# A change to a kernel

A Trainium2 kernel in raw Bass. Each change is traced through the code before it is run; then its result is given, and at the end why.

## The inputs

From the reference program:

~~~python
D_MODEL = 1024
BATCH = 1
SEQ = 512
DEPTH = 2
HEAD_DIM = 64
N_HEADS = 16
DIL_WINDOWS = (128, 512, 2048)
DIL_RATES = (1, 4, 16)
N_DIL = 3
N_KV_HEADS = 2
CMP_STRIDE = 16
CMP_LEN = 32
CMP_HIDDEN = 128
SEL_BLOCK = 64
N_SELECT = 16
SLIDE_WINDOW = 512
D_FF = 2816
Q_BLOCK = 128
ROPE_THETA = 10000.0
EPS = 1e-6
DEPTH_2 = 1
D_MIX = D_MODEL
D_LRU = D_MIX // 2
D_CONV = D_MIX - D_LRU
LRU_HEADS = 8
LRU_HEAD_DIM = D_LRU // LRU_HEADS
LRU_CONV_WIDTH = 4
LRU_C = 8.0
LRU_A_MIN = 0.9
LRU_A_MAX = 0.999
CONV_GROUPS = 8
CONV_GROUP_DIM = D_CONV // CONV_GROUPS
CONF_KERNEL = 31
PEER_HEADS = 8
PEER_N_KEYS = 128
PEER_N_EXPERTS = PEER_N_KEYS ** 2
PEER_D_QUERY = 256
PEER_HALF = PEER_D_QUERY // 2
PEER_TOPK = 16
PEER_BLOCK = 128
_drawn_inputs = setup_inputs
def setup_inputs(seed=0):
    out = dict(first_inputs(seed))
    for name, value in second_inputs(seed + 1).items():
        if name != "x":
            out[name + "_2"] = value
    return out
def setup_inputs(seed=0):
    import zlib
    import numpy as np
    out = dict(_drawn_inputs(seed))
    spreads = {}
    factors = {'a_q_gain': 6.881,
     'a_k_gain': 7.149,
     'kv_norm_g': 4.644,
     'kv_k_gain': 8.0,
     'b_q_gain': 8.0,
     'lru_b_rg_2': 36.591,
     'lru_b_ig_2': 7.661,
     'conf_norm_g_2': 13.964,
     'conf_norm_b_2': 15.289,
     'beta_lru_2': 17.473,
     'beta_conv_2': 18.682,
     'ffn_norm_g_2': 15.642,
     'final_norm_g_2': 8.694,
     'mix_norm_g_2': 2.744}
    for name, (base, spread) in spreads.items():
        noise = np.random.default_rng([zlib.crc32(name.encode()), seed]).standard_normal(out[name].shape)
        drawn = base * np.exp(spread * noise) if base else spread * noise
        out[name] = __import__('jax').numpy.asarray(drawn.astype(out[name].dtype))
    for name, factor in factors.items():
        out[name] = (out[name] * factor).astype(out[name].dtype)
    return out
~~~

## The kernel

This version passes the check below. Parts that the changes do not touch are left out, as marked.

~~~python
import concourse.bass as bass
import numpy as np
from concourse import mybir
from contextlib import ExitStack
F32 = mybir.dt.float32
F32R = mybir.dt.float32r
BF16 = mybir.dt.bfloat16
U32 = mybir.dt.uint32
ALU = mybir.AluOpType
ACT = mybir.ActivationFunctionType
AX = mybir.AxisListType
P = 128
T = 512
D = 1024
KT = D // P
DFF = 2816
FT = DFF // P
HD = 64
NH = 16
# ... lines 20 to 30 left out
COLS = dict(norm_g=48, b_ada=160, kv_g=8, mix_g=8, lconv_w=16, lconv_b=4, b_rg=8, b_ig=8, lam=8,
# ... lines 32 to 39 left out
def scratch(k, ctx, name, shape, dt=F32):
    k.made += 1
    return ctx.enter_context(k.nc.sbuf_tensor(f"{name}_{k.made}", shape, dt))
# ... lines 43 to 63 left out
def split_hi(k, i, c):
    if isinstance(i, int) and i * 2 + c >= N_SLABS:
        return
    k.nc.scalar.wait_ge(k.raw_in[c % 2], 16 * (i + c // 2 + 1))
    k.nc.scalar.wait_ge(k.slab_used, 2 * i + c + 1)
    k.nc.scalar.activation(k.whi[:, c % 2, :], k.raw[:, c % 2, :], ACT.Copy).then_inc(k.hi_in, 1)
def split_lo(k, i, c):
    if isinstance(i, int) and i * 2 + c >= N_SLABS:
        return
    nc = k.nc
    nc.vector.wait_ge(k.hi_in, 2 * i + c + 1)
    nc.vector.tensor_tensor(k.wlo[:, c % 2, :], k.raw[:, c % 2, :], k.whi[:, c % 2, :].bitcast(F32),
                            ALU.subtract).then_inc(k.raw_free, 1)
# ... lines 77 to 80 left out
def slab_ready(k, i, c):
    k.nc.tensor.wait_ge(k.raw_free, 2 * i + c + 3)
def mm3(k, out, slot, col, rhs_hi, rhs_lo, start, stop, m=P):
    mm = k.nc.tensor.matmul
    hi, lo = k.whi[:, slot, col:col + m], k.wlo[:, slot, col:col + m]
    mm(out, hi, rhs_hi, start=start, stop=False)
    mm(out, hi, rhs_lo, start=False, stop=False)
    return mm(out, lo, rhs_hi, start=False, stop=stop)
def mm3_moving(k, out, x_hi, x_lo, slot, col, n, start, stop):
    mm = k.nc.tensor.matmul
    hi, lo = k.whi[:, slot, col:col + n], k.wlo[:, slot, col:col + n]
    mm(out, x_hi, hi, start=start, stop=False)
    mm(out, x_hi, lo, start=False, stop=False)
    return mm(out, x_lo, hi, start=False, stop=stop)
# ... lines 95 to 97 left out
class Ada:
# ... lines 99 to 117 left out
    def credit(self, ve):
        ve.sem_inc(self.s["used"], self.ring)
    def add(self, i, m):
        k, ve = self.k, self.k.nc.vector
        ve.wait_ge(self.slot_in[m % self.ring], 16 * (4 * i + self.loaded + m // self.ring + 1))
        slot = self.slots[m % self.ring]
        ve.scalar_tensor_tensor(slot, slot, 1.0, self.c, ALU.mult, ALU.mult,
                                accum_out=k.mod[:, bass.ds(16 * i + m + 8 * self.base, 1)]).then_inc(self.s["used"], 1)
    def columns(self, i, half):
        k, ve = self.k, self.k.nc.vector
        ve.wait_ge(self.s["used"], 16 * i + 8 * half + 8 + self.ring)
        at = bass.ds(16 * i + 8 * (half + self.base), KT)
# ... lines 130 to 132 left out
    def gains(self, groups):
        k, ve = self.k, self.k.nc.vector
# ... lines 135 to 148 left out
        ins.then_inc(self.s["cols"], 1)
def stage_init(k, d):
    nc = k.nc
    with ExitStack() as ctx:
# ... lines 153 to 157 left out
        def _(sp):
            sp.dma_start(k.h[:], d["x"]).then_inc(const, 16)
            sp.dma_start(k.cols[:], d["cols"]).then_inc(par_in, 16)
            sp.dma_start(k.ident[:], d["ident"]).then_inc(const, 16)
            sp.wait_ge(const, 32)
            sp.sem_inc(k.n["h"], KT)
# ... lines 164 to 180 left out
        def _(pe):
            pe.sem_inc(k.slab_used, 2)
# ... lines 183 to 186 left out
        def _(ve):
            ve.sem_inc(k.raw_free, 2)
# ... lines 189 to 205 left out
SUM_BANK = 7
def norm_square(k, act, n, t, ring, total=None):
# ... lines 208 to 213 left out
    k.nc.scalar.activation(total if total is not None and n == 0 else ring[:, n % 2, :], k.h[:, t, :], ACT.Square)\
        .then_inc(k.n["sq"], 1)
def norm_add(k, ve, n, ring, total):
    ve.wait_ge(k.n["sq"], KT * k.norms + n + 1)
# ... lines 218 to 222 left out
        k.nc.tensor.matmul(bank(k, b), x, w, start=True, stop=True)
def norm_total(k, pe, total, rb=SUM_BANK):
# ... lines 225 to 229 left out
        last = k.nc.tensor.matmul(bank(k, SUM_BANK, 1, b), total[:, b * P:(b + 1) * P], k.ones[:, 0:1],
                                  start=b == 0, stop=b == NB - 1)
# ... lines 232 to 234 left out
def norm_sum(k, pe, n, ring):
    pe.wait_ge(k.n["sq"], KT * k.norms + n + 1)
    for b in range(NB):
        last = k.nc.tensor.matmul(bank(k, SUM_BANK, 1, b), ring[:, n % 2, b * P:(b + 1) * P], k.ones[:, 0:1],
                                  start=n == 0 and b == 0, stop=n == KT - 1 and b == NB - 1)
    last.then_inc(k.n["summed"], 1)
def norm_warm(k, act):
    k.nc.scalar.activation(k.r4[:, 2, 0:1], k.ident[:, 0:1], ACT.Sqrt)
def norm_std(k, act):
    act.wait_ge(k.n["summed"], KT * k.norms + KT)
    k.nc.scalar.activation(k.r4[:, 0, :], bank(k, SUM_BANK, NB), ACT.Sqrt, scale=1.0 / D, bias=k.eps[:, 0:1])\
# ... lines 246 to 250 left out
    V = k.nc.vector
    ve.wait_ge(k.n["std"], k.norms + 1)
    V.reciprocal(k.r4[:, 1, :], k.r4[:, 0, :]).then_inc(k.n["r4"], 1)
def norm_spread(k, pe, rb, norms):
    pe.wait_ge(k.n["r4"], norms)
    for b in range(NB):
# ... lines 257 to 299 stand in the diff
def mm3_tile_moving(k, pe, t, outs, slot, c, n):
    mm = k.nc.tensor.matmul
    pe.wait_ge(k.n["hi"], KT * k.heads + t + 1)
    for r, out in enumerate(outs):
        x = k.xh[:, t, r * P:(r + 1) * P]
        mm(out, x, k.whi[:, slot, c:c + n], start=t == 0, stop=False)
        mm(out, x, k.wlo[:, slot, c:c + n], start=False, stop=False)
    norm_tile(k, pe, t)
    for r, out in enumerate(outs):
        last = mm(out, k.xl[:, t, r * P:(r + 1) * P], k.whi[:, slot, c:c + n], start=False, stop=t == KT - 1)
    return last
def stage_ffn(k, name, norm, gate, d=None, ada_base=None):
# ... lines 312 to 316 left out
    with ExitStack() as ctx:
        hh = scratch(k, ctx, "hid_hi", [P, FT, T], F32R)
        hl = scratch(k, ctx, "hid_lo", [P, FT, T], F32R)
        sil = scratch(k, ctx, "silu", [P, 2, T], F32)
# ... lines 321 to 344 left out
        def _(act):
            def up(i, c, it):
                act.wait_ge(k.slab_used, 2 * i + f + c + 3)
                act.wait_ge(hid_lo, 2 * i + c + 1)
                nc.scalar.activation(sil[:, c % 2, :], bank(k, c % 2), ACT.Silu).then_inc(silu_ready, 1)
                act.wait_ge(prod_ready, 2 * i + c + 3)
# ... lines 351 to 357 stand in the diff
            two_step(act, n_out - 1, lambda i, c: split_hi(k, i, c), f + n_in + 2)
            norm_warm(k, act)
            for n, m in enumerate(LAST):
                norm_square(k, act, n, m, sil, total)
            if f > 0:
                split_hi(k, 0, f + n_in + n_out + 1)
            norm_std(k, act)
        @blk.vector
        def _(ve):
            ve.sem_inc(prod_ready, 2)
            ve.sem_inc(hid_lo, 2)
            if ada:
                ada.credit(ve)
            def up(i, c, it):
# ... lines 372 to 376 left out
                nc.vector.tensor_tensor(sil[:, c % 2, :], sil[:, c % 2, :], bank(k, 2 + c % 2),
                                        ALU.mult).then_inc(prod_ready, 1)
                ve.wait_ge(hid_hi, 2 * i + c + 1)
                nc.vector.tensor_tensor(hl[:, bass.ds(2 * i + c, 1), :], sil[:, c % 2:c % 2 + 1, :],
                                        hh[:, bass.ds(2 * i + c, 1), :].bitcast(F32), ALU.subtract).then_inc(hid_lo, 1)
# ... lines 382 to 388 stand in the diff
            if ada:
                ada.gains(6)
            two_step(ve, n_out - 1, lambda i, c: split_lo(k, i, c), f + n_in + 2)
            if ada:
                ve.wait_ge(ada.s["cols"], 1)
            for n, m in enumerate(LAST):
                if n < KT - 1:
                    ve.wait_ge(y_ready, n + 1)
                else:
                    ve.wait_ge(k.slab_used, f + n_in + n_out + 2)
                nc.vector.scalar_tensor_tensor(k.h[:, m, :], bank(k, m), gate[:, m:m + 1], k.h[:, m, :],
                                               ALU.mult, ALU.add).then_inc(k.n["h"], 1)
                if n > 1:
                    norm_add(k, ve, n - 1, sil, total)
            norm_add(k, ve, KT - 1, sil, total)
            norm_rinv(k, ve)
            if name in ("ffn01", "ffn11"):
                split_lo(k, 0, f + n_in + n_out + 1)
        @blk.tensor
        def _(pe):
            def up(i, c, it, first=False):
                slab_ready(k, i, f + c)
                pe.wait_ge(prod_ready, 2 * i + c + 1)
                for kt in range(KT if first else 0):
                    last = mm3_tile(k, pe, kt, [bank(k, c % 2), bank(k, 2 + c % 2)], (f + c) % 2,
                                    [kt * 256, kt * 256 + P])
                for half in range(0 if first else 2):
                    for kt in range(KT):
# ... lines 417 to 427 stand in the diff
                    up(3 * i + 3, c, i + 1)
            for c in range(18, n_in):
                up(0, c, None)
            def down(i, c, first=False, last_one=False):
                slab_ready(k, i, f + n_in + c)
                for n, m in enumerate((4, 5, 6, 7, 0, 1, 2, 3) if first else LAST if last_one else range(KT)):
# ... lines 434 to 444 left out
                    if last_one:
                        last.then_inc(y_ready if n < KT - 1 else k.slab_used, 1)
                if last_one:
                    norm_total(k, pe, total)
                else:
                    last.then_inc(k.slab_used, 1)
# ... lines 451 to 455 left out
def bank(k, b, n=T, at=0):
    return k.ps[:, b * T + at:b * T + at + n]
def heads(ap, n=8):
# ... lines 459 to 465 left out
def stage_project_dilated(k, d, hf, norm, qkT, vt, vw, mask):
    nc = k.nc
    f = FIRST["qkv"] + 18 * hf
    with ExitStack() as ctx:
        def sb(name, shape, dt=F32):
            return scratch(k, ctx, name, shape, dt)
        sq, a, b = (sb("dp_" + n, [P, T]) for n in ("sq", "a", "b"))
# ... lines 473 to 480 left out
        def wait_proj(eng, g, c, r):
            if r < NB - 1:
                eng.wait_ge(s["proj"], 9 * g + 3 * c + r + 1)
            else:
                eng.wait_ge(k.slab_used, 6 * g + f + 2 * c + 1 + 3)
# ... lines 486 to 496 left out
        def _(gp):
            gp.wait_ge(s["freed"], 16)
# ... lines 499 to 505 left out
        def _(pe):
            pe.sem_inc(s["tr"], 4)
            def group(g, first=False):
                for c in range(3):
                    for part in range(2):
                        slab_ready(k, 3 * g, f + 2 * c + part)
                        early = first and c == 0 and part == 0
                        for q in range(4 if early else 0):
                            if q == 0:
                                pe.wait_ge(s["freed"], 12 * g + NB)
                            last = mm3_tile_moving(k, pe, q, [bank(k, r) for r in range(NB)], f % 2, q * T, T)
                        for r in range(NB):
                            if part == 0 and not early:
                                pe.wait_ge(s["freed"], 12 * g + 4 * c + r + 1)
# ... lines 520 to 528 left out
                        last.then_inc(k.slab_used, 1)
                        if part == 0 and c > 0:
                            for r in range(NB):
                                n = 8 * g + 4 * (c - 1) + r
                                pe.wait_ge(s["rot"], n + 1)
                                pe.wait_ge(s["trc"], n + 1)
# ... lines 535 to 547 left out
        def _(act):
            act.sem_inc(s["trc"], 4)
            def group(g, first=False):
                for c in range(3):
                    if not (first and c == 0):
                        split_hi(k, 3 * g, f + 2 * c + 1)
                    if c > 0:
                        for r in range(NB):
                            act.wait_ge(s["tr"], 8 * g + 4 * (c - 1) + r + 5)
                            dst = qkT[:, c - 1, bass.ds(g, 1), :, r * P:(r + 1) * P].rearrange("p a h m -> p (a h) m")
                            nc.scalar.activation(dst, heads(bank(k, 4 + r), 4), ACT.Copy).then_inc(s["trc"], 1)
                    split_hi(k, 3 * g, f + 2 * c + 2)
                    for r in range(NB if c < 2 else 0):
                        n = 8 * g + 4 * c + r
                        wait_proj(act, g, c, r)
                        nc.scalar.activation(sq[:], bank(k, r), ACT.Square).then_inc(s["sq"], 1)
# ... lines 564 to 574 left out
        def _(ve):
            V = nc.vector
            ve.sem_inc(s["freed"], 4)
            def group(g, first=False):
                for c in range(3):
                    if not (first and c == 0):
                        split_lo(k, 3 * g, f + 2 * c + 1)
                    if c == 2:
                        split_lo(k, 3 * g, f + 2 * c + 2)
                        for r in range(NB):
                            wait_proj(ve, g, c, r)
                            V.tensor_copy(vt[:, bass.ds(g, 1), r, :].rearrange("p a n -> p (a n)"),
                                          bank(k, r)).then_inc(s["freed"], 1)
                        continue
                    gain = gains[:, bass.ds(g + 3 * c, 1), :]
# ... lines 590 to 592 left out
                    V.tensor_tensor(tab[:, :, 1, 32:64], rope[:, :, 1, 32:64],
                                    gain[:, :, 0:32].to_broadcast([P, NB, 32]), ALU.mult).then_inc(s["tab"], 1)
                    split_lo(k, 3 * g, f + 2 * c + 2)
                    ve.wait_ge(s["tab"], 2 * g + c + 1)
                    for r in range(NB + 1):
                        n = 8 * g + 4 * c + r
                        if r < NB:
                            ve.wait_ge(s["sq"], n + 1)
                            V.tensor_reduce(ss[:], heads(sq[:]), AX.X, ALU.add).then_inc(s["chain"], 1)
                            ve.wait_ge(s["chain"], 2 * n + 1)
                            V.tensor_scalar(ss[:], ss[:], 1.0 / HD, EPS, ALU.mult, ALU.add).then_inc(s["var"], 1)
                        if r > 0:
                            before = heads(t[:, (r - 1) % 2, :])
                            ve.wait_ge(s["freed"], 12 * g + 4 * c + r + 4)
                            V.tensor_tensor(heads(a[:]), before, over_heads(tab[:, r - 1, 0, :]), ALU.mult)
                        if r < NB:
# ... lines 609 to 611 left out
                            V.tensor_tensor(heads(t[:, r % 2, :]), heads(bank(k, r)), rinv[:].unsqueeze(2).to_broadcast([P, 8, HD]),
                                            ALU.mult).then_inc(s["freed"], 1)
# ... lines 614 to 633 left out
def stage_attend_dilated(k, d, hf, qkT, vt, vw, mask):
    nc = k.nc
    U = 4 * NB
    with ExitStack() as ctx:
# ... lines 638 to 662 left out
        def _(pe):
# ... lines 664 to 680 left out
            def turn(u, h2):
                v = 2 * u + h2
                pe.wait_ge(s["scaled"], v + 1)
# ... lines 684 to 757 left out
        def _(ve):
# ... lines 759 to 769 left out
            def scaled(u, h2):
                v = 2 * u + h2
                ve.wait_ge(s["exp"], v + 1)
                V.reciprocal(w[:, u % 3, h2:h2 + 1], den[:, u % 3, h2:h2 + 1]).then_inc(s["w"], 1)
                ve.wait_ge(s["w"], v + 1)
                V.tensor_scalar(sm[:, u % 3, h2, :], sm[:, u % 3, h2, :], w[:, u % 3, h2:h2 + 1], None, ALU.mult)\
                    .then_inc(s["scaled"], 1)
# ... lines 777 to 794 left out
def stage_out_projection(k, name, gate, permuted=False, attention=True, saved=False, lru=None, rb=SUM_BANK):
    nc = k.nc
    f = FIRST[name]
    with ExitStack() as ctx:
# ... lines 799 to 813 left out
        def _(pe):
# ... lines 815 to 818 left out
            if lru is not None:
                slab_ready(k, 0, f)
                for kt in (4, 5, 6, 7, 0, 1, 2, 3):
                    if kt < 4:
                        pe.wait_ge(s["lo"], kt + 1)
                    for half in range(2):
                        last = mm3(k, out(half), f % 2, kt * 256 + half * P, k.xh[:, kt, :], k.xl[:, kt, :],
                                   kt == 4, kt == 3)
                        if kt == 3:
                            last.then_inc(k.slab_used if half else s["y"], 1)
            for c in range(0 if lru is None else 1, 4):
                slab_ready(k, 0, f + c)
                for half in range(2):
                    m = 2 * c + half
                    if attention and m == 0:
                        pe.wait_ge(s["lo"], KT)
# ... lines 835 to 837 left out
                    last.then_inc(k.slab_used if half else s["y"], 1)
            norm_total(k, pe, total, rb)
        @blk.scalar
        def _(act):
            for kt in range(KT if attention else 0):
                act.wait_ge(s["tr"], kt + 1)
                nc.scalar.activation(k.xh[:, kt, :], bank(k, kt), ACT.Copy).then_inc(s["hi"], 1)
            for kt in range(0 if lru is None else 4):
                act.wait_ge(s["scaled"], kt + 1)
                nc.scalar.activation(k.xh[:, kt, :], lru[:, kt, :], ACT.Copy).then_inc(s["hi"], 1)
# ... lines 848 to 857 left out
        def _(ve):
            for kt in range(KT if attention else 0):
                ve.wait_ge(s["hi"], kt + 1)
                nc.vector.tensor_tensor(k.xl[:, kt, :], bank(k, kt), k.xh[:, kt, :].bitcast(F32), ALU.subtract)\
                    .then_inc(s["lo"], 1)
            def low(kt):
                ve.wait_ge(s["hi"], kt + 1)
                nc.vector.tensor_tensor(k.xl[:, kt, :], lru[:, kt, :], k.xh[:, kt, :].bitcast(F32), ALU.subtract)\
                    .then_inc(s["lo"], 1)
            for kt in range(0 if lru is None else 4):
                nc.vector.scalar_tensor_tensor(lru[:, kt, :], lru[:, kt, :], col(k, "beta_l", kt), bank(k, LRU_SPREAD),
                                               ALU.mult, ALU.mult).then_inc(s["scaled"], 1)
# ... lines 870 to 873 left out
            for c in range(4):
                split_lo(k, 0, f + 1 + c)
                for half in range(2):
                    m = 2 * c + half
                    ve.wait_ge(*((k.slab_used, f + c + 3) if half else (s["y"], c + 1)))
# ... lines 879 to 891 left out
                    elif half == 0 and c == 1:
# ... lines 893 to 896 left out
            split_lo(k, 0, f + 5)
    k.norms += 1
def stage_dilated(k, d, norm, gate):
    nc = k.nc
    with ExitStack() as ctx:
        qkT = scratch(k, ctx, "qkT", [P, 2, 3, 4, T], F32)
        v = scratch(k, ctx, "v_tok", [P, 2 + 3 * NB, T], F32)
        vt = v[:, 2:, :].rearrange("p (g r) n -> p g r n", g=3)
        vw = v[:, 0:6, :].rearrange("p (w j) n -> p w j n", w=3)
        mask = scratch(k, ctx, "mask_dil", [P, NB, T], F32)
        for hf in range(2):
# ... lines 908 to 914 stand in the diff
    with ExitStack() as ctx:
        def sb(name, shape, dt=F32):
            return scratch(k, ctx, name, shape, dt)
        w1, w2 = sb("phi1", [P, 2, 16, P]), sb("phi2", [P, 2, HD])
        pos = sb("cmp_pos", [P, 2, 32])
        ct = sb("cmp_t", [P, 2, T])
        win = sb("cmp_win", [P, 2, 16, 2, NC])
        hid = sb("cmp_hid", [P, 4, NC])
        rope, gains = sb("kv_rope", [P, NB, 2, HD]), sb("kv_gains", [P, 3, HD])
        sq, t, a, b, rot = (sb("kv_" + n, [P, NB, 2, HD]) for n in ("sq", "t", "a", "b", "rot"))
        st = sb("kv_st", [P, 2, 8])
        kT, vn = sb("nsa_kT", [HD, 2, 2, T]), sb("nsa_v", [P, 2, NB, P])
        kcT, vc = sb("nsa_kcT", [HD, 2, 31]), sb("nsa_vc", [31, 2, HD])
        s = signals(k, ctx, "kv_", ("const", "ct", "hid", "sq", "std", "kt", "win", "red", "var", "rinv", "tn", "gn", "mul", "rot",
              "freed", "ph1", "tr", "ph2", "trc", "kc", "vc", "kept"))
# ... lines 930 to 936 stand in the diff
                             (rope[:], d["rope_nat"]), (gains[:], d["gains"][:, 7:10, :])):
                sp.dma_start(dst, src).then_inc(s["const"], 16)
            for c in range(3):
                load_slab(k, sp, 0, f + 2 + c)
            sp.wait_ge(s["freed"], 2)
            sp.dma_start(k.kv_dram["vn"], vn[:]).then_inc(s["kept"], 16)
            sp.wait_ge(s["kt"], 4)
            sp.dma_start(k.kv_dram["kT"], kT[:]).then_inc(s["kept"], 16)
            sp.wait_ge(s["vc"], 1)
            sp.dma_start(k.kv_dram["vc"], vc[:]).then_inc(s["kept"], 16)
# ... lines 947 to 955 stand in the diff
            last.then_inc(k.slab_used, 1)
            for c in (1, 2):
                slab_ready(k, 0, f + c)
                if c == 2:
                    pe.wait_ge(s["freed"], 1)
                for r in range(NB):
                    for kt in range(KT):
                        last = mm3_moving(k, k.ps[:, r * T:r * T + 256], k.xh[:, kt, r * P:(r + 1) * P],
                                          k.xl[:, kt, r * P:(r + 1) * P], (f + c) % 2, kt * 256, 256,
                                          kt == 0, kt == KT - 1)
                last.then_inc(k.slab_used, 1)
                if c == 1:
                    pe.wait_ge(s["const"], 80)
                    pe.wait_ge(s["win"], 1)
                    for i in range(2):
                        for l in range(16):
                            last = nc.tensor.matmul(bank(k, 6, 2 * NC, i * 64), w1[:, i, l, :],
# ... lines 973 to 978 left out
                for h in range(2):
                    for r in range(NB):
                        last = nc.tensor.transpose(k.ps[0:HD, (4 + h) * T + r * P:(4 + h) * T + (r + 1) * P],
                                                   rot[:, r, h, :], k.ident[:])
                last.then_inc(s["tr"], 1)
# ... lines 984 to 997 stand in the diff
            act.wait_ge(k.slab_used, f + 3)
            nc.scalar.activation(ct[:], k.ps[:, 4 * T:6 * T].rearrange("p (i t) -> p i t", i=2),
                                 ACT.Copy).then_inc(s["ct"], 1)
            split_hi(k, 0, f + 2)
            for c in (1, 2):
                act.wait_ge(k.slab_used, f + c + 3)
                nc.scalar.activation(sq[:].rearrange("p r h d -> p r (h d)"), tok(0, P), ACT.Square)\
# ... lines 1005 to 1010 stand in the diff
                        nc.scalar.activation(hid[:, 2 * i:2 * i + 2, :].rearrange("p h c -> p (h c)"),
                                             bank(k, 6, 2 * NC, i * 64), ACT.Silu).then_inc(s["hid"], 1)
                act.wait_ge(s["tr"], c)
                for h in range(2):
                    nc.scalar.activation(kT[:, c - 1, h, :], k.ps[0:HD, (4 + h) * T:(5 + h) * T], ACT.Copy)\
# ... lines 1016 to 1029 stand in the diff
            norm_low(k, ve, ct, mod[0], mod[1], SUM_BANK)
            ve.wait_ge(s["const"], 80)
            ve.wait_ge(s["ct"], 1)
            blocks = ct[:].rearrange("p i (c l) -> p i l c", l=16)
            for i in range(2):
                for part in range(2):
                    for odd in range(2):
                        for h in range(2):
                            src = slice(HD * h, HD * h + HD)
                            last = V.tensor_tensor(win[HD * odd:HD * odd + HD, i, 8 * part:8 * part + 8, h, :],
                                                   blocks[src, i, odd::2, part:part + NC],
                                                   pos[src, i, 16 * part + odd:16 * part + 16:2].unsqueeze(2)
                                                   .to_broadcast([HD, 8, NC]), ALU.add)
            last.then_inc(s["win"], 1)
            split_lo(k, 0, f + 2)
            def norm(c, rows, squares, source, dest, stat, gain):
                ve.wait_ge(s["sq"], c)
# ... lines 1047 to 1057 left out
                V.tensor_tensor(dest.rearrange("p r h d -> p (r h) d") if len(dest.shape) == 4 else dest,
                                dest.rearrange("p r h d -> p (r h) d") if len(dest.shape) == 4 else dest,
                                gain, ALU.mult).then_inc(s["gn"], 1)
            for c in (1, 2):
                norm(c, P, sq[:].rearrange("p r h d -> p (r h) d"),
                     tok(0, P).rearrange("p r (h d) -> p r h d", h=2), t[:], (st[:, 0, :], st[:, 1, :]),
                     over_heads(gains[:, c, :]))
                V.tensor_copy(vn[:, c - 1, :, :], tok(P, P)).then_inc(s["freed"], 1)
                ve.wait_ge(s["gn"], c)
                both = lambda ap: ap.unsqueeze(2).to_broadcast([P, NB, 2, ap.shape[2]])
                V.tensor_tensor(a[:], t[:], both(rope[:, :, 0, :]), ALU.mult)
                V.tensor_tensor(b[:, :, :, 0:32], t[:, :, :, 32:64], both(rope[:, :, 1, 0:32]), ALU.mult)
                V.tensor_tensor(b[:, :, :, 32:64], t[:, :, :, 0:32], both(rope[:, :, 1, 32:64]), ALU.mult)\
                    .then_inc(s["mul"], 1)
                ve.wait_ge(s["mul"], c)
                if c == 2:
                    ve.wait_ge(s["tr"], 1)
# ... lines 1075 to 1084 stand in the diff
def stage_project_nsa(k, d, norm, qT, gates, rs, kk, kc, vz, vcb, qs, causal, mcmp):
    nc = k.nc
    f = FIRST["wq"]
    with ExitStack() as ctx:
        def sb(name, shape, dt=F32):
            return scratch(k, ctx, name, shape, dt)
        sq, a, b = (sb("nq_" + n, [P, T]) for n in ("sq", "a", "b"))
# ... lines 1092 to 1099 left out
        s = signals(k, ctx, "nq_", ("zero", "keys", "keys_hi", "keys_lo", "const", "proj", "sq", "red", "var", "std", "freed", "mul",
              "q", "q0", "tr", "trc", "tab", "wgh", "wgl", "gates", "gT", "gtr", "gcopy", "kept", "masks", "qhi0", "qhi"))
        blk = ctx.enter_context(nc.Block(no_gpsimd_drain=True))
        def wait_proj(eng, c, r):
            eng.wait_ge(*((s["proj"], 3 * c + r + 1) if r < 3 else (k.slab_used, f + 2 * c + 4)))
        @blk.sync
        def _(sp):
# ... lines 1107 to 1118 left out
            for h in range(2):
                sp.dma_start(vcb[32 * h:32 * h + 31, :, HD * h:HD * h + HD], k.kv_dram["vc"]).then_inc(s["kept"], 16)
# ... lines 1121 to 1129 left out
        def _(gp):
# ... lines 1131 to 1134 left out
            gp.wait_ge(s["trc"], 8)
# ... lines 1136 to 1140 left out
        def _(pe):
            def transposes(c):
                for r in range(NB):
                    pe.wait_ge(s["q0"], 4 * c + r + 1)
                    for i in range(2):
# ... lines 1146 to 1148 left out
                        if n >= 4:
                            pe.wait_ge(s["trc"], n - 3)
# ... lines 1151 to 1155 left out
            for c in range(2):
                for part in range(2):
# ... lines 1158 to 1161 left out
                    for r in range(NB):
                        if part == 0 and c == 1:
                            pe.wait_ge(s["freed"], r + 1)
# ... lines 1165 to 1174 left out
                    last.then_inc(k.slab_used, 1)
# ... lines 1176 to 1192 left out
        def _(act):
            def copies(first, last):
                for n in range(first, last):
                    c, (r, i) = n // 8, divmod(n % 8, 2)
                    act.wait_ge(s["tr"], n + 1)
                    nc.scalar.activation(qT[:, i, 4 * c:4 * c + 4, r * P:(r + 1) * P], heads(bank(k, 4 + n % 4), 4),
                                         ACT.Copy, scale=1.0 if i else gain_row[:, 0:1]).then_inc(s["trc"], 1)
# ... lines 1200 to 1202 left out
            for c in range(2):
                if c == 1:
                    act.wait_ge(s["gates"], 1)
                    act.wait_ge(s["tab"], 1)
                    nc.scalar.activation(gT, k.ps[0:48, 4 * T:5 * T], ACT.Sigmoid).then_inc(s["gT"], 1)
# ... lines 1208 to 1213 left out
                    act.wait_ge(s["trc"], 8)
# ... lines 1215 to 1220 left out
                for r in range(NB):
# ... lines 1222 to 1230 left out
                    nc.scalar.activation(sq[:], bank(k, r), ACT.Square).then_inc(s["sq"], 1)
# ... lines 1232 to 1237 left out
        def _(ve):
# ... lines 1239 to 1246 left out
            for c in range(2):
# ... lines 1248 to 1256 left out
                for r in range(NB):
                    n = 4 * c + r
                    raw = heads(bank(k, r))
                    ve.wait_ge(s["sq"], n + 1)
                    V.tensor_reduce(ss[:, r, 8 * c:8 * c + 8], heads(sq[:]), AX.X, ALU.add).then_inc(s["red"], 1)
# ... lines 1262 to 1265 left out
                    rope_mul(V, raw, heads(a[:]), heads(b[:]), tab[:, r, 0, :], tab[:, r, 1, :]).then_inc(s["mul"], 1)
                    ve.wait_ge(s["mul"], n + 1)
                    ve.sem_inc(s["freed"], 1)
# ... lines 1269 to 1279 left out
def stage_attend_nsa(k, d, qT, gates, rs, kk, kc, vz, vcb, qs, causal, mcmp):
    nc = k.nc
    NC, G, PAIRS = 32, 2 * NH, NH // 2
    with ExitStack() as ctx:
# ... lines 1284 to 1324 left out
        def _(pe):
# ... lines 1326 to 1353 left out
            def turn(g, c):
                if c == 0:
                    pe.wait_ge(s["scaled"], g + 1)
# ... lines 1357 to 1388 left out
            for g in range(-4, G + 1):
                ahead, now, turned = g + 4 < G, 0 <= g < G, 0 <= g + 1 < G
# ... lines 1391 to 1418 left out
        def _(act):
# ... lines 1420 to 1440 left out
            def copy_c(p):
# ... lines 1442 to 1445 left out
                A(ptc[:, p % 2, :], k.ps[0:2 * NC, (2 + n % 4) * T:(3 + n % 4) * T], ACT.Copy).then_inc(s["copied"], 1)
# ... lines 1447 to 1469 left out
        def _(ve):
# ... lines 1471 to 1544 left out
            for g in range(-4, G):
                scaling, ahead, compressed = 0 <= g + 2 < G, g + 4 < G, g % 4 == 3 and g + 1 < G
# ... lines 1547 to 1599 left out
    V = k.nc.vector
# ... lines 1601 to 1609 left out
    V = k.nc.vector
# ... lines 1611 to 1629 left out
    V = k.nc.vector
# ... lines 1631 to 1633 left out
    for n, (tap, to, at, size) in enumerate(((0, 2, 0, T - 2), (1, 1, 0, T - 1), (3, 0, 1, T - 1))):
# ... lines 1635 to 1737 left out
def stage_branches(k, z, y, glu, acc, diag, xc, wgt, gones, rows, sel, ls, mx):
    nc = k.nc
    with ExitStack() as ctx:
# ... lines 1741 to 1879 left out
        def _(ve):
# ... lines 1881 to 1909 left out
            def scaled(t):
                ve.wait_ge(s["spc"], 1)
                V.scalar_tensor_tensor(y[:, 4 + t, :], y[:, 4 + t, :], col(k, "beta_c", t), bank(k, CONV_SPREAD),
                                       ALU.mult, ALU.mult).then_inc(s["scaled"], 1)
# ... lines 1914 to 1972 left out
AT_V = 8 + N_U
# ... lines 1974 to 1994 left out
def stage_peer(k, d, norm, out):
# ... lines 1996 to 1998 left out
    PAIRS = 4 * 16 + 12 * 4
    with ExitStack() as ctx:
# ... lines 2001 to 2032 left out
        with ExitStack() as part:
# ... lines 2034 to 2038 left out
            sq, ot, gain = sb("px_sq", [P, D]), sb("px_o", [P, 2, D]), sb("px_gain", [P, D])
# ... lines 2040 to 2060 left out
        def value_steps(eng, body, between=None):
# ... lines 2062 to 2179 left out
        def keys_of(pe, h, j, i, n, between=None):
# ... lines 2181 to 2197 left out
        def values(pe, h, j, first=False, final=False):
            pe.wait_ge(s["lo"], 4 * h + 2 * j + 2)
            slab_ready(k, h, f + AT_V + j)
            slot = (f + AT_V + j) % 2
            for r in ((2, 0, 1) if first else range(NBD)):
# ... lines 2203 to 2205 left out
                for dh in range(2):
                    for half in range(2):
                        at = half * D + dh * T
                        hi, lo = gh[:, j % 2, half, tok], gl[:, j % 2, half, tok]
# ... lines 2210 to 2218 left out
        def _(pe):
# ... lines 2220 to 2246 left out
            def last_step(n):
                def between(half):
# ... lines 2249 to 2268 left out
        def _(act):
# ... lines 2270 to 2304 left out
            def his(h, j):
                for half in range(2):
# ... lines 2307 to 2309 left out
                    A(gh[:, j % 2, half, :], pd[:, half, :], ACT.Copy).then_inc(s["hi"], 1)
            norm_high(k, act, norm_ring, norm[1])
            query_copy(0, 0, f)
            act.sem_inc(s["g"], 4)
# ... lines 2314 to 2338 left out
            act.sem_inc(s["act_a"], 1)
# ... lines 2340 to 2384 left out
            for n, r in enumerate(ORDER):
                act.wait_ge(s["sum"], n + 1)
                A(sq[:], h_tok[:, r, :], ACT.Square, accum_out=fin[:, 0, r:r + 1]).then_inc(s["sq"], 1)
# ... lines 2388 to 2390 left out
        def _(ve):
# ... lines 2392 to 2397 left out
            tiles = [(r, h) for r in range(NB) for h in range(2)]
# ... lines 2399 to 2482 left out
            def products(h, j):
                V.wait_ge(a_in[j % 2], 16 * h + 16 * (j // 2) + 16)
                for half in range(2):
                    if half == 0 and not (isinstance(h, int) and 2 * h + j < 1):
                        V.wait_ge(s["lo"], 4 * h + 2 * j)
# ... lines 2488 to 2507 left out
            def lows(h, j):
                for half in range(2):
                    V.wait_ge(s["hi"], 4 * h + 2 * j + half + 1)
                    V.tensor_tensor(gl[:, j % 2, half, :], pd[:, half, :], gh[:, j % 2, half, :].bitcast(F32),
                                    ALU.subtract).then_inc(s["lo"], 1)
            ve.sem_inc(s["ch"], 2 * STEPS)
# ... lines 2514 to 2534 left out
            ve.sem_inc(s["chained"], 1)
# ... lines 2536 to 2594 left out
            def add(n):
# ... lines 2596 to 2601 left out
                V.tensor_tensor(h_tok[:, r, :], h_tok[:, r, :], k.ps[:, 2 * r * T:2 * (r + 1) * T], ALU.add).then_inc(s["sum"], 1)
            def finish(n):
                r = ORDER[n]
                ve.wait_ge(s["sq"], n + 1)
# ... lines 2606 to 2613 left out
            ve.wait_ge(s["gain"], 16)
# ... lines 2615 to 2671 left out
def build(nc, d, out):
# ... lines 2673 to 2675 left out
    with ExitStack() as ctx:
        def sb(name, shape, dt=F32):
            return ctx.enter_context(nc.sbuf_tensor(name, shape, dt))
        k.cols = sb("cols", [P, N_COLS])
        k.mod = sb("mod", [P, COLS["b_ada"]])
        k.gain = sb("gain", [P, 56])
        k.gate = sb("gate", [P, 48])
        k.ident = sb("ident", [P, P])
# ... lines 2684 to 2693 left out
        k.ps = ctx.enter_context(nc.psum_tensor("ps", [P, 8 * T], F32))
# ... lines 2695 to 2701 left out
        k.slab_used = ctx.enter_context(nc.semaphore("slab_used"))
        k.norms = k.heads = 0
        k.n = {n: ctx.enter_context(nc.semaphore("norm_" + n)) for n in
               ("h", "sq", "summed", "std", "r4", "r", "scaled", "hi", "lo")}
        k.w_dram = d["slabs"]
        k.h_dram = nc.dram_tensor("h_dram", [P, KT * T], F32).ap()
        k.kv_dram = {n: nc.dram_tensor(f"{n}_dram", shape, F32).ap() for n, shape in (
            ("kT", [HD, 2, 2, T]), ("vn", [P, 2, NB, P]), ("kcT", [HD, 2, 31]), ("vc", [31, 2, HD]))}
# ... lines 2710 to 2712 left out
        def ga(l, s):
            return k.gain[:, 24 * l + 8 * s:24 * l + 8 * s + 8], k.mod[:, shift_of(l, s):shift_of(l, s) + 8]
        def gt(l, s):
            return k.gate[:, 24 * l + 8 * s:24 * l + 8 * s + 8]
        stages = [
            lambda: stage_init(k, d),
# ... lines 2719 to 2725 stand in the diff
            lambda: stage_mixer(k, d, (col(k, "mix_g", 0, 8), None)),
            lambda: stage_peer(k, d, (col(k, "ffn_g", 0, 8), None), out),
        ]
        for stage in stages:
            stage()
def layouts(np, x, c, norm_g, w_ada, b_ada, ffn_w_in, ffn_w_out, a_w_qkv, a_q_gain, a_k_gain, a_w_o, kv_norm_g,
# ... lines 2732 to 2736 left out
    def tiles(v):
# ... lines 2738 to 2745 left out
    def put(name, a, at=0):
# ... lines 2747 to 2767 left out
    cols = dict(norm_g=tiles(norm_g), b_ada=np.concatenate(
# ... lines 2769 to 2774 left out
    a = dict(
        x=np.asarray(x, f)[0].T.reshape(KT, P, T).transpose(1, 0, 2),
        cols=np.concatenate([cols[n] for n in COLS], 1),
        ident=np.eye(P, dtype=f), c_rows=np.broadcast_to(np.asarray(c, f), (P, D)), w_ada=np.concatenate(ada, 0), slabs=slabs,
# ... lines 2779 to 2792 left out
~~~

## The check

Each version is built for the chip and then run in the instruction-level simulator with its race detector on. The run must end, and the outputs must be finite and agree with the reference within bounds. A version can fail by a data race, a semaphore race, a deadlock, NaN or inf, wrong values, a read of memory that it has not written, or a refusal by the build. The simulator fills memory that was never written with NaN and refuses most reads of bytes that still belong to an earlier tile.

## Change 1, to the kernel above

~~~diff
--- before.py
+++ after.py
@@ -257,43 +257,45 @@
         last = k.nc.tensor.matmul(bank(k, rb, P, b * P), k.r4[:, 1, b:b + 1].to_broadcast([P, P]), k.ident[:],
                                   start=True, stop=True)
     last.then_inc(k.n["r"], 1)
-def norm_high(k, act, stage, shift, between=None):
-    for t in range(KT):
-        act.wait_ge(k.n["scaled"], KT * k.heads + t + 1)
+def norm_high(k, act, stage, shift, between=None, tiles=range(KT), ahead=0):
+    for t in tiles:
+        at = KT * (k.heads + ahead) + t + 1
+        act.wait_ge(k.n["scaled"], at)
         k.nc.scalar.activation(k.xh[:, t, :], stage[:, t % 2, :], ACT.Identity,
                                bias=0.0 if shift is None else shift[:, t:t + 1]).then_inc(k.n["hi"], 1)
         if t == 2 and between:
             between()
-def norm_low(k, ve, stage, gain, shift, rb, permuted=False, between=None):
+def norm_low(k, ve, stage, gain, shift, rb, permuted=False, between=None, tiles=range(KT), ahead=0):
     V = k.nc.vector
-    ve.wait_ge(k.n["r"], k.heads + 1)
+    done = KT * (k.heads + ahead)
+    ve.wait_ge(k.n["r"], k.heads + ahead + 1)
     def scaled(t):
         if t > 1:
-            ve.wait_ge(k.n["lo"], KT * k.heads + t - 1)
+            ve.wait_ge(k.n["lo"], done + t - 1)
         src, r, dst = k.h[:, t, :], bank(k, rb), stage[:, t % 2, :]
         if permuted:
             src = src.rearrange("p (m r) -> p r m", r=4)
             r = r.rearrange("p (m r) -> p r m", r=4)
             dst = dst.rearrange("p (r m) -> p r m", r=4)
         V.scalar_tensor_tensor(dst, src, gain[:, t:t + 1], r, ALU.mult, ALU.mult).then_inc(k.n["scaled"], 1)
-    scaled(0)
-    for t in range(KT):
-        if t + 1 < KT:
+    scaled(tiles[0])
+    for t in tiles:
+        if t + 1 in tiles:
             scaled(t + 1)
-        ve.wait_ge(k.n["hi"], KT * k.heads + t + 1)
+        ve.wait_ge(k.n["hi"], done + t + 1)
         V.scalar_tensor_tensor(k.xl[:, t, :], stage[:, t % 2, :], 0.0 if shift is None else shift[:, t:t + 1],
                                k.xh[:, t, :].bitcast(F32), ALU.add, ALU.subtract).then_inc(k.n["lo"], 1)
         if t == 4 and between:
             between()
-def norm_tile(k, pe, t):
-    pe.wait_ge(k.n["lo"], KT * k.heads + t + 1)
-def mm3_tile(k, pe, t, outs, slot, cols):
+def norm_tile(k, pe, t, ahead=0):
+    pe.wait_ge(k.n["lo"], KT * (k.heads + ahead) + t + 1)
+def mm3_tile(k, pe, t, outs, slot, cols, ahead=0):
     mm = k.nc.tensor.matmul
-    pe.wait_ge(k.n["hi"], KT * k.heads + t + 1)
+    pe.wait_ge(k.n["hi"], KT * (k.heads + ahead) + t + 1)
     for out, c in zip(outs, cols):
         mm(out, k.whi[:, slot, c:c + P], k.xh[:, t, :], start=t == 0, stop=False)
         mm(out, k.wlo[:, slot, c:c + P], k.xh[:, t, :], start=False, stop=False)
-    norm_tile(k, pe, t)
+    norm_tile(k, pe, t, ahead)
     for out, c in zip(outs, cols):
         last = mm(out, k.whi[:, slot, c:c + P], k.xl[:, t, :], start=False, stop=t == KT - 1)
     return last
@@ -351,7 +353,8 @@
                 nc.scalar.activation(hh[:, bass.ds(2 * i + c, 1), :], sil[:, c % 2:c % 2 + 1, :],
                                      ACT.Copy).then_inc(hid_hi, 1)
                 split_hi(k, i, f + c + 2)
-            norm_high(k, act, sil, norm[1], None if f > 0 else lambda: split_hi(k, 0, f + 1))
+            if name != "ffn10":
+                norm_high(k, act, sil, norm[1], None if f > 0 else lambda: split_hi(k, 0, f + 1))
             if ada:
                 ada.silu_c(act)
             up_steps(act, up)
@@ -382,7 +385,8 @@
                 if making and c % 3 == 2:
                     ada.columns(it, c // 3)
                 split_lo(k, i, f + c + 2)
-            norm_low(k, ve, sil, norm[0], norm[1], SUM_BANK, between=None if f > 0 else lambda: split_lo(k, 0, f + 1))
+            if name != "ffn10":
+                norm_low(k, ve, sil, norm[0], norm[1], SUM_BANK, between=None if f > 0 else lambda: split_lo(k, 0, f + 1))
             if ada:
                 ve.wait_ge(ada.s["c"], 1)
             up_steps(ve, up)
@@ -417,11 +421,11 @@
                         last = mm3(k, bank(k, 2 * half + c % 2), (f + c) % 2, kt * 256 + half * P, k.xh[:, kt, :],
                                    k.xl[:, kt, :], kt == 0, kt == KT - 1)
                 last.then_inc(k.slab_used, 1)
-            if f == 0 or name == "ffn10":
+            if f == 0:
                 norm_spread(k, pe, SUM_BANK, k.norms)
-            else:
+            elif name != "ffn10":
                 norm_start(k, pe, f)
-            for c in range(6):
+            for c in range(1 if name == "ffn10" else 0, 6):
                 up(0, c, 0, c == 0)
             with pe.Fori(0, 2) as i:
                 for c in range(6):
@@ -908,7 +912,7 @@
             stage_project_dilated(k, d, hf, norm, qkT, vt, vw, mask)
             stage_attend_dilated(k, d, hf, qkT, vt, vw, mask)
     stage_out_projection(k, "awo", gate, permuted=True, attention=False, saved=True)
-def stage_shared_kv(k, d, mod):
+def stage_shared_kv(k, d, mod, coming):
     nc = k.nc
     f = FIRST["wkv"]
     NC = 31
@@ -930,7 +934,8 @@
         blk = ctx.enter_context(nc.Block(no_gpsimd_drain=True))
         def tok(c0, n):
             return k.ps[:].rearrange("p (b n) -> p b n", b=8)[:, 0:NB, c0:c0 + n]
-        k2 = k.ps[0:NC, 7 * T:7 * T + 2 * HD].rearrange("p (h d) -> p h d", h=2)
+        K2 = 6 * T + 2 * P
+        k2 = k.ps[0:NC, K2:K2 + 2 * HD].rearrange("p (h d) -> p h d", h=2)
         @blk.sync
         def _(sp):
             for dst, src in ((w1[:], d["phi_w1"]), (w2[:], d["phi_w2"]), (pos[:], d["cmp_pos"]),
@@ -947,9 +952,16 @@
             sp.wait_ge(s["kc"], 1)
             sp.dma_start(k.kv_dram["kcT"], kcT[:]).then_inc(s["kept"], 16)
             sp.wait_ge(s["kept"], 64)
+        def turn_keys():
+            nc.tensor.wait_ge(s["gn"], 3)
+            for h in range(2):
+                last = nc.tensor.transpose(k.ps[0:HD, 6 * T + h * 32:6 * T + h * 32 + NC], t[0:NC, 0, h, :],
+                                           k.ident[0:NC, 0:NC])
+            last.then_inc(s["trc"], 1)
         @blk.tensor
         def _(pe):
             norm_start(k, pe, f)
+            pe.sem_inc(k.n["r"], 1)
             slab_ready(k, 0, f)
             for kt in range(KT):
                 last = mm3_tile(k, pe, kt, [bank(k, 4), bank(k, 5)], f % 2, [kt * 256, kt * 256 + P])
@@ -984,14 +996,16 @@
             pe.wait_ge(s["hid"], 2)
             for h in range(2):
                 for i in range(2):
-                    last = nc.tensor.matmul(k.ps[0:NC, 7 * T + (2 * i + h) * HD:7 * T + (2 * i + h + 1) * HD],
+                    last = nc.tensor.matmul(k.ps[0:NC, K2 + (2 * i + h) * HD:K2 + (2 * i + h + 1) * HD],
                                             hid[:, 2 * i + h, :], w2[:, i, :], start=True, stop=True)
             last.then_inc(s["ph2"], 1)
-            pe.wait_ge(s["gn"], 3)
-            for h in range(2):
-                last = nc.tensor.transpose(k.ps[0:HD, 6 * T + h * 32:6 * T + h * 32 + NC], t[0:NC, 0, h, :],
-                                           k.ident[0:NC, 0:NC])
-            last.then_inc(s["trc"], 1)
+            pe.wait_ge(s["freed"], 2)
+            slab_ready(k, 0, f + 3)
+            for kt in range(KT):
+                if kt == 4:
+                    turn_keys()
+                last = mm3_tile(k, pe, kt, [bank(k, 0), bank(k, 2)], (f + 3) % 2, [kt * 256, kt * 256 + P], ahead=1)
+            last.then_inc(k.slab_used, 1)
         @blk.scalar
         def _(act):
             norm_high(k, act, ct, mod[1])
@@ -1005,6 +1019,9 @@
                     .then_inc(s["sq"], 1)
                 act.wait_ge(s["var"], c)
                 nc.scalar.activation(st[:, 0, :], st[:, 0, :], ACT.Sqrt).then_inc(s["std"], 1)
+                if c == 2:
+                    split_hi(k, 0, f + 4)
+                    norm_high(k, act, ct, coming[1], tiles=range(0, 2), ahead=1)
                 if c == 1:
                     act.wait_ge(s["ph1"], 1)
                     for i in range(2):
@@ -1016,14 +1033,16 @@
                         .then_inc(s["kt"], 1)
                 if c == 1:
                     split_hi(k, 0, f + 3)
-            split_hi(k, 0, f + 4)
+            norm_high(k, act, ct, coming[1], tiles=range(2, 3), ahead=1)
             act.wait_ge(s["ph2"], 1)
             nc.scalar.activation(sq[0:NC, 0], k2, ACT.Square).then_inc(s["sq"], 1)
             act.wait_ge(s["var"], 3)
             nc.scalar.activation(st[0:NC, 0, 0:2], st[0:NC, 0, 0:2], ACT.Sqrt).then_inc(s["std"], 1)
+            norm_high(k, act, ct, coming[1], tiles=range(3, 6), ahead=1)
             act.wait_ge(s["trc"], 1)
             nc.scalar.activation(kcT[:], k.ps[0:HD, 6 * T:6 * T + 64].rearrange("p (h c) -> p h c", h=2)[:, :, 0:NC],
                                  ACT.Copy).then_inc(s["kc"], 1)
+            norm_high(k, act, ct, coming[1], tiles=range(6, KT), ahead=1)
         @blk.vector
         def _(ve):
             V = nc.vector
@@ -1075,10 +1094,14 @@
                 V.tensor_tensor(rot[:], a[:], b[:], ALU.add).then_inc(s["rot"], 1)
                 if c == 1:
                     split_lo(k, 0, f + 3)
+            norm_low(k, ve, ct, coming[0], coming[1], SUM_BANK, tiles=range(0, 3), ahead=1)
+            ve.wait_ge(s["sq"], 3)
+            V.tensor_copy(vc[:].rearrange("p h d -> p (h d)"), k.ps[0:NC, K2 + P:K2 + 2 * P]).then_inc(s["vc"], 1)
             norm(3, NC, sq[0:NC, 0], k2, t[0:NC, 0], (st[0:NC, 0, 0:2], st[0:NC, 1, 0:2]),
                  gains[0:NC, 0, :].unsqueeze(1).to_broadcast([NC, 2, HD]))
-            V.tensor_copy(vc[:].rearrange("p h d -> p (h d)"), k.ps[0:NC, 7 * T + P:7 * T + 2 * P]).then_inc(s["vc"], 1)
+            norm_low(k, ve, ct, coming[0], coming[1], SUM_BANK, tiles=range(3, 6), ahead=1)
             split_lo(k, 0, f + 4)
+            norm_low(k, ve, ct, coming[0], coming[1], SUM_BANK, tiles=range(6, KT), ahead=1)
     k.heads += 1
 def own_rows(h):
     return slice(HD * (h % 2), HD * (h % 2) + HD), slice(HD - HD * (h % 2), P - HD * (h % 2))
@@ -2719,7 +2742,7 @@
             lambda: stage_ffn(k, "ffn00", ga(0, 0), gt(0, 0), d, 2),
             lambda: stage_dilated(k, d, ga(0, 1), gt(0, 1)),
             lambda: stage_ffn(k, "ffn01", ga(0, 2), gt(0, 2), d, 8),
-            lambda: stage_shared_kv(k, d, (k.gain[:, 48:56], k.mod[:, 72:80])),
+            lambda: stage_shared_kv(k, d, (k.gain[:, 48:56], k.mod[:, 72:80]), ga(1, 0)),
             lambda: stage_ffn(k, "ffn10", ga(1, 0), gt(1, 0), d, 14),
             lambda: stage_nsa(k, d, ga(1, 1), gt(1, 1)),
             lambda: stage_ffn(k, "ffn11", ga(1, 2), gt(1, 2)),
~~~

### Trace

**Step 1. Hunks in order.**
- `norm_high`, `norm_low`, `norm_tile` and `mm3_tile` gain `ahead`; the first two also gain `tiles`. They touch semaphores `r`, `scaled`, `hi`, `lo` and buffers `xh`, `xl`, `stage`.
- `stage_ffn`: ffn10 drops its norm on ACT, DVE and PE, and its up step c=0 on PE.
- `stage_shared_kv`: `k2` and the value half move from bank 7 to bank 6, columns 256 to 511. `turn_keys` is split out. `pe.sem_inc(k.n["r"], 1)` follows `norm_start`. PE gains eight `mm3_tile` calls into banks 0 and 2. ACT and DVE gain `ahead=1` norm pieces in `ct`. The `vc` copy moves ahead of `norm(3)`.
- `build` passes `ga(1, 0)` as `coming`.

**Step 2. Tile ranges.** Does splitting the loop break the two-slot ring? Let H be `k.heads` and done = 8(H+1).
- `range(0,3)`: scaled 0, scaled 1, low 0, scaled 2, low 1, low 2. The test `t + 1 in tiles` stops scaled 3.
- `range(3,6)`: scaled 3 waits `lo` ≥ done+2, already reached since low 2 gave done+3. It writes slot 1, last read by hi 1 and low 1.
- `range(6,8)`: scaled 6 waits done+5, then scaled 7 and lows 6 and 7.

ACT covers 0–1, 2, 3–5 and 6–7, which is every tile once. Its waits are done+t+1 on `scaled`, and DVE waits done+t+1 on `hi`. The counts agree.

**Step 3. Overwriting `xh`, `xl`, `ct`.** Could the early norm clobber operands PE still reads? `split_hi(k, 0, f + 4)` waits `slab_used` ≥ f+5. With two initial credits, that value means slab f+2 is finished, the last kv use of `xh` and `xl`. `norm_high` follows it on ACT, and DVE writes `xl[t]` only after `hi`. The `ct` readers are the `win` adds, earlier on DVE and completed before PE's `win` wait and the later chain. All closed by the `slab_used` wait and that chain.

**Step 4. Slabs.** ffn10's first slab must be f+3, and kv loads f+2 to f+4. `slab_ready(k, 0, f + 3)` waits `raw_free` ≥ f+6, met by `split_lo(k, 0, f + 3)` in c=1. After the new tiles `slab_used` becomes f+6, and ffn10's ACT `up` at c=0 waits for its own f+3, the same number. Slab f+4 is split by kv for ffn10's c=1. Columns `kt*256` and `kt*256+P` with banks 0 and 2 match `up(..., first=True)` at c=0. The count carries over.

**Step 5. Banks 0 and 2.** Do kv token readers still hold them? `pe.wait_ge(s["freed"], 2)` follows the c=2 `vn` copy, after `norm` has read `tok(0, P)` on DVE and after DVE's wait for `sq` 2. ACT and DVE are thus out. ffn10 reads the banks after the stage. No conflict.

**Step 6. Bank 6.** Phase 1 occupies columns 0–125 and the key transposes 0–62. `k2` covers 256–383 and the value half 384–511; 256+4·64 = 512 fits. PE waits `hid` 2 before phase 2, so the Silu reads are over. The moved `vc` copy waits `sq` 3, after ACT's Square of `k2`. `turn_keys` waits `gn` 3, after DVE's `norm(3)` and the earlier `vc` copy. ACT reads the transposes after `trc`. Each `start=True` clears bits rather than bytes, and nothing accumulates across these groups. Ordered.

**Step 7. Cyclic waits?** ACT does hi 0 and 1, waits `tr` 2, copies kT, does hi 2, then waits `ph2`. DVE reaches low 2 after hi 2, then waits `sq` 3. PE's `tr` 2 needs `rot` 2, given before DVE's norm piece. PE's `ph2` needs `hid` 2 from c=1. Next, DVE `norm(3)` gives `gn` 3, and ACT sends Sqrt and hi 3–5. PE takes kt 0–3, needing low 3, then `turn_keys`; ACT copies kcT and does hi 6–7. DVE meanwhile does low 3–5, splits f+4 and takes 6–7. PE kt 4 to 7 finish. No wait here needs work that comes later in this order, so the printed order runs through.

**Step 8. ffn10 without its norm.** PE starts at c=1 with `first=False`, with no `hi` or `lo` wait. The kv tile kt=7 already waited for all eight. `prod_ready` for c=1 is 2, the initial credit. The removed norm pieces leave no counter short: `scaled`, `hi` and `lo` got eight each in kv. `r` gets its second count from the added `sem_inc`. Gain and shift come from an earlier Ada pass, whose `gains` lines are left out.

**Step 9. The added increment of `r`.** What does H+1 now mean? In kv the sequence on PE is `norm_start(k, pe, f)`, then `pe.sem_inc(k.n["r"], 1)`. `norm_start` is left out; the visible spread writes bank 7 with four matmuls and ends in `last.then_inc(k.n["r"], 1)`. Let `r` be H. DVE's ordinary `norm_low` waits `ve.wait_ge(k.n["r"], k.heads + ahead + 1)`, that is H+1, before reading bank 7.

Two increments can raise H to H+1: the matmul's at completion and the bare one. The Trainium skill's PSUM page says an increment on a sequencer-only instruction can fire once earlier matmuls are dispatched, while they are still in flight. No printed wait on `r` stands between them. Concretely: r4 arrives, four matmuls are dispatched, the bare increment takes `r` to H+1, DVE passes and reads bank 7 while PE writes it; later the matmul takes `r` to H+2.

Do the other bare increments show this to be harmless? `ve.wait_ge(s["mul"], n + 1)` precedes `ve.sem_inc(s["freed"], 1)`, so there completion was waited for. The ones in `stage_init` are starting credits. Neither supports the unguarded form. The next PE line, `slab_ready`, stands after the increment and cannot order it. The `ahead=1` wait for H+2 is sound, since it needs both counts; the H+1 wait is not.

**Step 10. Bank 7 lifetime.** Moving `k2` keeps `r` in bank 7 to the last `ahead` tile. No printed kv line writes bank 7 after the spread.

**Step 11. Weighing.** Steps 2 to 8 and 10 close. Step 9 stays open: one wait value can be met by two differently timed increments, and the printed lines give no ordering. The forecast is a semaphore race on `norm_r`, with the bank 7 read under the spread as its data consequence. The remaining chance of passing rests on the unseen tail of `norm_start` waiting for the spread, or on the increment being held behind the matmuls.

Verdict before the run: it fails with a semaphore race (chance of passing: 38 in 100).

### Result

The version passed the check.

## Why change 1 passed

A near version failed with a data race:

~~~text
PsumBankConflict: PSUM bank conflict (core 0): DVE READ(ps) and the earlier Activation READ(ps) both use PSUM bank 6, partitions 0-31, and nothing orders them: the earlier instruction is Activation instruction #569 and engine DVE is only synchronized with Activation instructions through #568.
Prior Instruction I-9960 : ACT Activation wait:S[kv_ph2]>=1 out=[dt.float32@kv_sq_55_set:[[512, 31], [1, 128]]] in=[dt.float32@ps_set+3328:[[4096, 31], [1, 128]], 0, 1, 0] func=ActivationFunctionType.Square  update:S[kv_sq]++1
[cut]
~~~

From that version to this one:

~~~diff
--- before.py
+++ after.py
@@ -1096,5 +1096,5 @@
                     split_lo(k, 0, f + 3)
             norm_low(k, ve, ct, coming[0], coming[1], SUM_BANK, tiles=range(0, 3), ahead=1)
-            ve.wait_ge(s["ph2"], 1)
+            ve.wait_ge(s["sq"], 3)
             V.tensor_copy(vc[:].rearrange("p h d -> p (h d)"), k.ps[0:NC, K2 + P:K2 + 2 * P]).then_inc(s["vc"], 1)
             norm(3, NC, sq[0:NC, 0], k2, t[0:NC, 0], (st[0:NC, 0, 0:2], st[0:NC, 1, 0:2]),
~~~

The easiest place to break was bank 6. `k2` and the value half now share it, so ACT's `nc.scalar.activation(sq[0:NC, 0], k2, ACT.Square)` and DVE's `vc` copy read one bank on the same partitions. Both become ready on the same event, PE's increment of `ph2`.

The line that keeps them apart is `ve.wait_ge(s["sq"], 3)` before `V.tensor_copy(vc[:]...`. The Square itself carries the third `sq` increment (two come from c=1 and c=2), so DVE reads only after ACT's read has completed.

The near version had `ve.wait_ge(s["ph2"], 1)` there. Its message names `DVE READ(ps)` against Activation instruction #569, which waits `S[kv_ph2]>=1`, reads `ps` at element 3328 of the partition (6·512 + 256, the start of `k2`) and updates `S[kv_sq]`: the Square. DVE was synchronized only through #568. The DVE reader is likely the `vc` copy; its instruction is cut from the message.

The deciding rule is in the PSUM skill page and the message: two different engines may not be in one bank and 32-partition quadrant unordered, even for two reads at disjoint columns. Later PE and ACT uses of bank 6 follow `gn` 3 and `trc`, which come after the copy.

The trace in hindsight. Step 9 went wrong. It took "The added increment of `r`" as a race between `last.then_inc(k.n["r"], 1)` and the bare `sem_inc`, on the ground that no printed line holds the second behind the first. The body of `norm_start` is not printed, so the step could not establish the order either way. The run reported no race there; by what means it is ordered is not shown, and the simulator pass does not settle the chip, where the PSUM page's warning about increments on sequencer-only instructions still stands. The accepted kernel does contain the bare increment; whether `norm_start` ends in the printed spread is not shown. Step 9 also called the bare increments in `stage_init` starting credits, which is not true of all: `sp.sem_inc(k.n["h"], KT)` follows `sp.wait_ge(const, 32)`, a wait for loads to complete.

Step 6 did name the true protection, "the moved `vc` copy waits `sq` 3, after ACT's Square of `k2`", but treated it as routine ordering, without saying that two reads of bank 6 would conflict. Step 7's order for DVE and ACT agrees with the pass. Step 3 asserted the `ct` readers' order from a chain; the code has one: the last `win` add increments `win`, PE waits for it before the c=1 transposes that increment `tr`, and DVE waits `tr` 1 at c=2, before the new writes of `ct`.

To carry over. When a change moves PSUM data into a bank that two engines read, check that one engine's access waits on the other's completion, not merely on the shared producer, even if both only read and the columns differ.
